# Two-layer conditioned network with state-space, Fourier and attention branches

A Trainium2 kernel in Tile, and a series of changes to it. Each change is traced through the code, then its result is given.

Each of the `DEPTH = 2` layers modulates normalized activations into high and low float32r parts, `hh` and `hl`, and `dense` streams weight blocks against them with three matmuls per product (`mm3`) into "pd" banks. `ada_first_gen` computes the layer-0 shift and scale from the Silu of `c` and `c_ctx`, while `x_gen` prepares the nine token tiles that `load_x` brings in. The state-space, Fourier and attention branches are Python generators that are interleaved, so all instructions share one code order and pass intermediates through DRAM tiles. In PSUM "pd" and "pt" have two slots each, "pv" has one, and "pa" is a single three-bank tile. Tracked reads and writes put the waits between engines and DMAs, and a tile takes its tag's slot at its first write, once an earlier tile has released it.

## The inputs

The reference program's inputs, by name, type and shape:

~~~text
x_prompt: float32 [1, 128, 1024]
x_sample: float32 [1, 1024, 1024]
cache_k: float32 [1, 2, 128, 2, 64]
cache_v: float32 [1, 2, 128, 2, 64]
state_ssm: float32 [1, 2, 2, 32, 64, 2]
c: float32 [1, 1024]
c_ctx: float32 [1024]
norm_g: float32 [2, 1024]
ada_w: float32 [2, 1024, 3072]
ada_b: float32 [2, 3072]
w_in: float32 [2, 1024, 3328]
ssm_a_re: float32 [2, 2, 32, 64]
ssm_a_im: float32 [2, 2, 32, 64]
ssm_log_dt: float32 [2, 2, 32]
ssm_b_re: float32 [2, 2, 32, 64, 16]
ssm_b_im: float32 [2, 2, 32, 64, 16]
ssm_c_re: float32 [2, 2, 32, 16, 64]
ssm_c_im: float32 [2, 2, 32, 16, 64]
ssm_d: float32 [2, 512]
glu_w: float32 [2, 512, 1024]
fnet_w: float32 [2, 512, 512]
q_gain: float32 [2, 64]
k_gain: float32 [2, 64]
w_branch: float32 [2, 3, 512, 1024]
merge_w: float32 [2, 1024, 3072]
merge_b: float32 [2, 3072]
w_out: float32 [2, 1024, 1024]
final_g: float32 [1024]
~~~

## The kernel

This version passes the check below. Parts that the changes do not touch are left out, as marked.

~~~python
import math
from contextlib import ExitStack, contextmanager
import numpy as np
import concourse.bass as bass
import concourse.tile as tile
from concourse import mybir
F = mybir.dt.float32
R = mybir.dt.float32r
AF = mybir.ActivationFunctionType
OP = mybir.AluOpType
AX = mybir.AxisListType
PSUM = bass.MemoryType.PSUM
DRAM = bass.MemoryType.DRAM
D = 1024
DEPTH = 2
SP = 128
SL = 1024
NT = SP + SL
BW = 512
KD = D // 128
HD = 64
NH = 8
NG = 32
SP_P = 16
NSTATE = 64
EPS = 1e-6
TS = [(0, 384), (384, 384), (768, 384)]
C_AIN, C_AG, C_FIN, C_FG, C_Q, C_KV, C_CG = 0, 512, 1024, 1536, 2048, 2560, 2816
TWO_PI = 2.0 * math.pi
MAGIC = 12582912.0
# ... lines 31 to 35 left out
def shape_constants():
# ... lines 37 to 61 left out
    col = np.tile(np.arange(64), SL // 64).astype(np.float32)
# ... lines 63 to 73 left out
    k["sel"] = np.tile(np.eye(2, dtype=np.float32), (2, 1))
    return k
PACE = (1, 1)
HGB = 3
HELD = 2
NA = 1
QT = 20
def drive(*gens):
    live = [[0.0, g, float(t)] for g, t in gens]
    while live:
        e = min(live, key=lambda x: x[0])
        try:
            e[0] += (next(e[1]) or 1.0) / e[2]
        except StopIteration:
            live.remove(e)
class Program:
    def __init__(self, ctx, tc, I, O, dbg=None):
        self.ctx, self.tc, self.nc, self.I, self.O, self.dbg = ctx, tc, tc.nc, I, O, dbg or {}
        self.perm = ctx.enter_context(tc.tile_pool(name="perm", bufs=1))
        self.ps = ctx.enter_context(tc.tile_pool(name="ps", bufs=1, space=PSUM))
        self.dp = ctx.enter_context(tc.tile_pool(name="dr", bufs=1, space=DRAM))
        self.hh, self.hl = {}, {}
    def sb(self, tag, shape, dtype=F, bufs=1, pool=None):
        return (pool or self.perm).tile(shape, dtype, name=tag, tag=tag, bufs=bufs)
    def jo(self):
        return self.sb("jo", [128, 384], bufs=3)
    def jt(self, src):
        t = self.sb("jt", [128, 384], bufs=3)
        self.dma(t, src)
        return t
    def pst(self, tag, shape=(128, 512), dtype=F):
        return self.ps.tile(list(shape), dtype, name=tag, tag=tag, bufs={"pd": 2, "pt": 2, "pv": 1, "pa": 1}[tag])
    def dma(self, out, in_):
        if in_.dtype == R:
            out, in_ = out.bitcast(F), in_.bitcast(F)
        return self.nc.sync.dma_start(out, in_)
# ... lines 110 to 113 left out
    def act(self, out, in_, func=AF.Copy, bias=None, scale=None, accum=None):
        kw = {}
        if bias is not None:
            kw["bias"] = bias
        if scale is not None:
            kw["scale"] = scale
        if accum is not None:
            kw["accum_out"] = accum
        return self.nc.scalar.activation(out, in_, func, **kw)
    def tt(self, out, a, b, op, e=None):
        return (e or self.nc.vector).tensor_tensor(out=out, in0=a, in1=b, op=op)
    def stt(self, out, a, s, b, op0, op1, e=None, accum=None):
        kw = {} if accum is None else {"accum_out": accum}
        return (e or self.nc.vector).scalar_tensor_tensor(out, a, s, b, op0=op0, op1=op1, **kw)
    def sub_pool(self, out, a, hi):
        return self.tt(out, a, hi.bitcast(F), OP.subtract, e=self.nc.gpsimd)
    def split_sb(self, hi, lo, src):
        self.act(hi, src)
        self.sub_pool(lo, src, hi)
    def split_ps(self, hi, lo, src):
        self.act(hi, src)
        self.tt(lo, src, hi.bitcast(F), OP.subtract)
    def mm3(self, out, w, x, first, last):
        self.mm(out, w[0], x[0], first, False)
        self.mm(out, w[0], x[1], False, False)
        self.mm(out, w[1], x[0], False, last)
    def mm(self, out, w, x, first=True, last=True, **kw):
        return self.nc.tensor.matmul(out, w, x, start=first, stop=last, **kw)
    def tr(self, out, in_, ident=None):
        i = self.ident if ident is None else ident
        n = in_.shape[0]
        return self.nc.tensor.transpose(out, in_, i[:n, :n])
    def setup(self):
        nc, I = self.nc, self.I
        self.ident = self.sb("ident", [128, 128])
        self.dma(self.ident, I["ident"])
        pdma = nc.gpsimd.dma_start
        self.ones = self.sb("ones", [128, 1])
        nc.vector.memset(self.ones, 1.0)
        self.fold = self.sb("fold", [128, 32])
        for i in range(4):
            nc.vector.tensor_copy(self.fold[32 * i:32 * i + 32], self.ident[32 * i:32 * i + 32, 32 * i:32 * i + 32])
        self.fold4 = self.sb("fold4", [128, 2], pool=self.xp)
        nc.vector.tensor_reduce(self.fold4, self.ident.rearrange("p (q c) -> p c q", c=32)[:, 0:2], axis=AX.X, op=OP.add)
        self.half9 = self.sb("half", [128, 9])
        nc.gpsimd.memset(self.half9, -0.5)
        self.half = self.half9[:, :8]
        self.fv = {}
        vecs = [[("c", I["c"][0], 8), ("c_ctx", I["c_ctx"], 8)], [("norm_g", I["norm_g"], 16), ("ada_b", I["ada_b"], 48), ("merge_b", I["merge_b"], 48)]]
        for i, vs in enumerate(vecs):
# ... lines 164 to 176 left out
            if i == 0:
                self.load_x(0, 3)
        self.mods = {}
        self.silp = self.sb("silp", [128, KD, 32], pool=self.xp)
        nc.gpsimd.memset(self.silp, 0.0)
        self.silc = self.sb("silc", [128, KD, 2])
        sc = self.silc
        self.act(sc[:, :, 0], self.fv["c_ctx", 0], AF.Silu)
        self.act(sc[:, :, 1], self.fv["c", 0], AF.Silu)
        nc.vector.tensor_copy(self.silp[:, :, 0:2], sc)
        self.hmb = []
        for l in range(DEPTH):
            t = self.sb(f"hmb{l}", [128, 24])
            nc.vector.tensor_scalar(t, self.fv["merge_b", l], 0.5, None, op0=OP.mult)
            self.hmb.append(t)
        self.dmask = self.sb("dmask", [128, 16])
        pdma(self.dmask, I["dmask"])
        self.identr = self.sb("identr", [128, 128], R)
        pdma(self.identr, I["ident"])
        self.xT_d = [self.dp.tile([D, NT], F, name=f"xTd{l}") for l in range(DEPTH)]
    def vec_cols(self, v):
# ... lines 198 to 215 left out
    def dense_start(self):
        self.blocks, self.units, self.uload, self.usplit, self.upos = [], [], {}, {}, 0
        self.nl = self.nsplit = 0
# ... lines 219 to 225 left out
    def dense_ahead(self, u, la=3, sa=1):
# ... lines 227 to 229 left out
        while self.nsplit < min(len(self.units), u + sa + 1):
            self.usplit[self.nsplit] = self.wsplit(*self.uload.pop(self.nsplit))
            self.nsplit += 1
    def dense(self, n):
        for _ in range(n):
            b = self.blocks.pop(0)
            u0 = b["u"][0]
            nk = b["nk"]
            if b.get("pre"):
                b["pre"]()
            js = b.get("js", (0, 1, 2))
            for j in js:
                w = TS[j][1]
                ps = self.pst("pd")
                for k in range(nk):
                    u = u0 + k // 4
                    if k % 4 == 0:
                        self.dense_ahead(u)
                    hi, lo = self.usplit[u]
                    self.mm3(ps[:, :w], (hi[:, k % 4], lo[:, k % 4]), b["rhs"](k, j), k == 0, k == nk - 1)
                    if k % 4 == 3 and k < nk - 1:
                        yield 4 * 3 * 163
                b["evac"](j, ps[:, :w])
                if j == js[-1]:
                    for u in b["u"]:
                        self.usplit.pop(u)
                yield 4 * 3 * 163
    def ada_alloc(self, l):
        if l not in self.mods:
            mod = self.sb(f"mod{l}", [128, 24, 2])
            A = self.sb(f"modA{l}", [128, 8, 2])
            self.mods[l] = dict(mod=mod, A=A, B=mod[:, 0:8], G=mod[:, 16:24])
    def ada_load(self, l, pool, bufs, o, k):
        st = self.sb("aw", [128, 2, 512], bufs=bufs, pool=pool)
        self.dma(st, self.I["ada_w"][l, 256 * k:256 * k + 256, 512 * o:512 * o + 512].rearrange("(a p) n -> p a n", p=128))
        return st
    def ada_first_gen(self, l, pool, parts):
# ... lines 267 to 269 left out
        def load(i):
            ld[i] = self.ada_load(l, pool, bufs, *units[i])
            if i % 4 == 3:
                for t in ((3,), (4, 5), (6,), (7, 8))[i // 4]:
                    self.load_x(t, t + 1)
        for i in range(bufs):
            load(i)
        pa = self.ps.tile([128, 3, 512], F, name="pa", tag="pa", bufs=1)
        for i, (o, k) in enumerate(units):
            ps = pa[:, i // 4 % 3]
            st = ld.pop(i)
            for h in range(2):
                q = 2 * (k % 2) + h
                self.mm(ps[32 * q:32 * q + 32], self.silp[:, 2 * k + h], st[:, h], k < 2, k >= 2, tile_position=(0, 32 * q))
            if i + bufs < len(units):
                load(i + bufs)
            if k == 3:
                row = self.sb("adarow", [128, 512], bufs=1, pool=pool)
                self.act(row, ps)
                pc = self.pst("pv")
                for b in range(4):
                    self.mm(pc[:, 2 * b:2 * b + 2], row[:, 128 * b:128 * b + 128], self.fold4)
                self.ada_out(l, o, pc)
                yield o
    def ada_out(self, l, o, pc):
        mod, A = self.mods[l]["mod"], self.mods[l]["A"]
        s = slice(4 * o, 4 * o + 4)
        pcv = pc[:, :8].rearrange("p (m c) -> p m c", c=2)
        self.tt(mod[:, s], pcv, self.fv["ada_b", l][:, s][:, :, None].to_broadcast([128, 4, 2]), OP.add)
        if o in (2, 3):
            g = slice(4 * (o - 2), 4 * (o - 2) + 4)
            self.stt(A[:, g], mod[:, s], 1.0, self.fv["norm_g", l][:, g][:, :, None].to_broadcast([128, 4, 2]), OP.add, OP.mult)
    def ada_side_gen(self, l, pool, parts, bufs=3):
# ... lines 303 to 331 left out
    def load_x(self, t0, t1):
        I = self.I
        if t0 == 0:
            self.xt3 = [self.sb(f"hl{j}", [128, KD, 384]).rearrange("p k n -> p (k n)").rearrange("p (t d) -> p t d", t=3) for j in range(3)]
            self.xtok = [self.xt3[t // 3][:, t % 3] for t in range(9)]
        for t in range(t0, t1):
            src = (I["x_prompt"][0] if t == 0 else I["x_sample"][0]).rearrange("(c s) d -> s c d", s=8)
            self.dma(self.xtok[t], src if t == 0 else src[t - 1])
    def x_gen(self, xT, ssq):
        scr = self.sb("hh2", [128, KD, 384]).rearrange("p k n -> p (k n)")
        for t in range(9):
# ... lines 343 to 358 left out
    def ssq_alloc(self):
        return [self.sb(f"ssq{j}", [128, 384], pool=self.np_) for j in range(3)]
# ... lines 361 to 380 left out
    def rstd_of(self, acc, j):
        ps = self.pst("pv")
        for i in range(3):
            self.mm(ps[:, i:i + 1], acc[j][:, 128 * i:128 * i + 128], self.ones)
        return self.rstd_cols(ps[:, :3], 3)
    def h_tiles(self, js=(0, 1, 2)):
        for j in js:
            self.hh[j] = self.sb(f"hh{j}", [128, KD, 384], R)
            self.hl[j] = self.sb(f"hl{j}", [128, KD, 384], R)
    def h_unit(self, l, j, k, x, rb, tmp):
        A, B = self.mods[l]["A"], self.mods[l]["B"]
        for (o, w, c) in (((0, 128, 0), (128, 256, 1)) if j == 0 else ((0, 384, 1),)):
            q = slice(o, o + w)
            if rb is None:
                self.nc.vector.tensor_scalar(tmp[:, q], x[:, q], A[:, k, c:c + 1], None, op0=OP.mult)
            else:
                self.stt(tmp[:, q], x[:, q], A[:, k, c:c + 1], rb[:, q], OP.mult, OP.mult)
            self.act(self.hh[j][:, k, q], tmp[:, q], AF.Identity, bias=B[:, k, c:c + 1])
            self.stt(self.hl[j][:, k, q], tmp[:, q], B[:, k, c:c + 1], self.hh[j][:, k, q].bitcast(F), OP.add, OP.subtract)
    def xr_tile(self):
        return self.sb("xr", [128, 384], bufs=3, pool=self.np_)
    def h_gen(self, l, xT, acc, js):
        for j in js:
            self.h_tiles((j,))
            r = self.rstd_of(acc, j)
            yield 4000
            rb = self.rstd_rows(r)
            for k in range(KD):
                self.h_unit(l, j, k, xT[:, k, 384 * j:384 * j + 384], rb, self.xr_tile())
                yield 900
    def rb_first(self, ssq, j):
        c = slice(3 * j, 3 * j + 3)
        self.tt(ssq[:, 0, c], ssq[:, 0, c], ssq[:, 1, c], OP.add)
        self.rb[j] = self.rstd_rows(self.rstd_cols(ssq[:, 0, c], 3), 3)
    def xr_first(self, xT, k):
        self.tt(self.xr0[:, k], xT[:, k, 0:384], self.rb[0], OP.mult)
    def h_first(self, xT, j, k):
        if j == 0:
            self.h_unit(0, j, k, self.xr0[:, k], None, self.xr_tile())
        else:
            self.h_unit(0, j, k, xT[:, k, 384 * j:384 * j + 384], self.rb[j], self.xr_tile())
    def rhs_h(self, k, j):
        return self.hh[j][:, k], self.hl[j][:, k]
    def colblk(self, w, c0, b, nk=8):
        return [w[512 * u:512 * u + 512, c0 + 128 * b:c0 + 128 * b + 128] for u in range(nk // 4)]
    def dma_rows(self, d, b, j, t, store):
        r = slice(128 * b, 128 * b + 128)
        if not isinstance(d, tuple):
            parts = [(d[r, 384 * j:384 * j + 384], t)]
        elif j == 0:
            parts = [(d[0][r], t[:, 0:128]), (d[1][r, 0:256], t[:, 128:384])]
        else:
            parts = [(d[1][r, 384 * j - 128:384 * j + 256], t)]
        for m, v in parts:
            self.dma(*((m, v) if store else (v, m)))
# ... lines 436 to 444 left out
    def ssm_setup_gen(self, l):
        nc, I, P = self.nc, self.I, self.gp
        V = nc.vector
        S = {}
        def small(n, shape=(128, 32), tmp=True):
            return self.sb("sst_" + n if tmp else "ss_" + n, list(shape), pool=P if tmp else self.ep if n == "EB" else self.sp)
        lam = {}
# ... lines 452 to 569 left out
    def u_load(self, a_d, o):
        U = self.sb("ssU", [128, 8, 145], bufs=2, pool=self.gp)
# ... lines 572 to 583 left out
    def state_gen(self, l, a_d):
# ... lines 585 to 590 left out
        for i in range(8):
# ... lines 592 to 599 left out
            BA = self.sb("ss_BA", [128, 2, 4, 128], bufs=1, pool=self.gp)
# ... lines 601 to 606 left out
            U = Us[i // 2]
            for q in range(4):
                g = g0 + q
                ps = self.pst("pv") if q % 2 else self.ps.tile([128, 3, 512], F, name="pa", tag="pa", bufs=1)[:, 0]
# ... lines 611 to 619 left out
    def scan_gen(self, l):
        S, H = self.S, self.H
        for k in range(128):
            n = 2 if k < 16 else 1
            if n == 2:
                cur, nxt = H[:, :, :, k:k + 18:17], H[:, :, :, k + 1:k + 19:17]
                AR = S["AR"][:, :, :, None].to_broadcast([128, 2, 32, 2])
                AI = S["AI"][:, :, :, None].to_broadcast([128, 2, 32, 2])
            else:
                cur, nxt = H[:, :, :, k + 17:k + 18], H[:, :, :, k + 18:k + 19]
                AR, AI = S["AR"][:, :, :, None], S["AI"][:, :, :, None]
# ... lines 631 to 638 left out
    def finals(self, l):
        H = self.H
# ... lines 641 to 648 left out
    def ssm_out_gen(self, l, a_d, y_d):
        nc, S, H = self.nc, self.S, self.H
        tp_d = self.dp.tile([8, 128, 8, 128], F, name=f"tpd{l}")
        Er, Ei = S["EC"][:, 0], S["EC"][:, 1]
        Cr, Cn = S["Cre"], S["Cim"]
        CK = self.sb("ss_CK", [128, 2, 4, 15, 16], pool=self.gp)
# ... lines 655 to 658 left out
        def coef_gen(i):
# ... lines 660 to 662 left out
            CA = self.sb("ss_CA", [128, 2, 4, 16, 8], bufs=3, pool=self.gp)
# ... lines 664 to 675 left out
        def toeplitz(i):
# ... lines 677 to 683 left out
            KV = self.sb("ss_KV", [128, 240], bufs=2, pool=self.gp)
# ... lines 685 to 690 left out
            T = self.sb("ss_TP", [128, 4, 16, 8], bufs=2, pool=self.gp)
# ... lines 692 to 700 left out
        def out_gen(i):
# ... lines 702 to 704 left out
            Y = self.Ys
            for q in range(4):
# ... lines 707 to 709 left out
                if q % 2 == 0:
                    pp = self.pst("pv") if q else self.ps.tile([128, 3, 512], F, name="pa", tag="pa", bufs=1)[:, 0]
# ... lines 712 to 738 left out
    def qkv_tables(self, l):
# ... lines 740 to 744 left out
        CG = self.sb("qk_CG", [128, 2, 8, 64], pool=P)
        SG = self.sb("qk_SG", [128, 2, 8, 64], pool=P)
# ... lines 747 to 755 left out
    def qkv_gen(self, l, qs_d, k_d, v_d, halves):
# ... lines 757 to 759 left out
        for half in halves:
            W = [[self.sb(f"qkW{u}{p}", [128, 4, 384], R, pool=P) for p in range(2)] for u in range(2)]
            def load(half, i):
                st = self.sb("jt", [128, 384], bufs=3)
                c0 = C_Q + 384 * (1 - half)
                self.dma(st, w[128 * i:128 * i + 128, c0:c0 + 384])
                self.qld.append(st)
# ... lines 767 to 792 left out
            def post2(t, ps, rs):
# ... lines 794 to 818 left out
                self.act(qt[:, :nq, 0], q3[:, :nq])
                self.tt(qt[:, :nq, 1], q3[:, :nq], qt[:, :nq, 0].bitcast(F), OP.subtract, e=None)
                if half == 0:
                    if t == 0:
                        nk_ = self.O[2][0, l].rearrange("(c s) k e -> s c (k e)", s=8)
                        nv_ = self.O[3][0, l].rearrange("(c s) k e -> s c (k e)", s=8)
                        for s in range(8):
                            self.dma(nk_[s], qr[16 * s:16 * s + 16, 128:256])
                            self.dma(nv_[s], vf[16 * s:16 * s + 16])
                    fin.append(self.k_split(q3[:, 2:4], t, k_d))
                def tail():
                    pa = self.ps.tile([128, 3, 512], R, name="pa", tag="pa", bufs=1)
                    fs = [f(pa[:, 2]) for f in fin]
                    for h in range(nq):
                        self.tr(pa[:, h // 4, 128 * (h % 4):128 * (h % 4) + 128], qt[:, h].rearrange("p a e -> p (a e)"), self.identr)
                    for f in fs:
                        f()
                    for h in range(0, nq, 4):
                        m = min(4, nq - h)
                        qo = self.sb("qk_qo", [128, 4, 128], R, bufs=2, pool=self.qp)
                        self.act(qo[:, :m], pa[:, h // 4, :128 * m].bitcast(F).rearrange("p (h n) -> p h n", n=128))
                        self.dma(qs_d[hq0 + h:hq0 + h + m, :, 128 * t:128 * t + 128].rearrange("h p n -> p h n"), qo[:, :m])
                return tail
            held = {}
            for t in range(10 if half else 12):
                if t == 7 and half == 0:
                    for i in range(3):
                        load(1, i)
                if t < 9:
                    j, o = t // 3, 128 * (t % 3)
# ... lines 849 to 872 left out
    def qtail_gen(self):
        for t in sorted(self.qtails):
            yield 1000
            self.qtails[t]()
# ... lines 877 to 882 left out
    def k_split(self, k3, t, k_d):
        P = self.gp
        kk = self.sb("qk_kk", [128, 2, 2, 2, 64], R, bufs=2, pool=P)
        kb = k3[:, :, None, :].to_broadcast([128, 2, 2, 64])
        self.act(kk[:, 0], kb)
        self.tt(kk[:, 1], kb, kk[:, 0].bitcast(F), OP.subtract)
        def tail(pT):
            for a in range(2):
                for kv in range(2):
                    self.tr(pT[:, 128 * (2 * kv + a):128 * (2 * kv + a) + 128], kk[:, a, kv].rearrange("p u e -> p (u e)"), self.identr)
            def out():
                ko = self.sb("qk_qo", [128, 4, 128], R, bufs=2, pool=self.qp)
                self.act(ko, pT.bitcast(F).rearrange("p (h n) -> p h n", n=128))
                self.dma(k_d[:, :, :, 128 * t:128 * t + 128].rearrange("k a p n -> p (k a) n"), ko)
            return out
        return tail
    def fnet_tables(self):
        self.dftl = [self.sb(f"fn_t{i}", [128, 4, 256], R, pool=self.gp) for i in range(4)]
        for i in range(4):
            self.nc.gpsimd.dma_start(self.dftl[i], self.I["dft_l"][i])
        self.dftc = self.sb("dftc", [128, 256], pool=self.gp)
        self.dma(self.dftc, self.I["dft_c"])
        self.dftp = self.sb("dftp", [128, 256], pool=self.gp)
        self.dma(self.dftp, self.I["dft_p"])
        self.alt = self.sb("fn_alt", [128, 1025], pool=self.gp)
        self.dma(self.alt, self.I["alt"].to_broadcast([128, 1025]))
    def fnet_gen(self, l, f_d, zf):
        nc, P = self.nc, self.gp
        V = nc.vector
        for g in range(4):
            X = self.sb("fn_X", [128, NT], bufs=2, pool=P)
            self.dma(X, f_d[128 * g:128 * g + 128, :])
            EO = self.sb("fn_EO", [128, 1028], bufs=1, pool=P)
            E, O = EO[:, 0:514], EO[:, 514:1028]
            for T, op in ((E, OP.add), (O, OP.subtract)):
                self.tt(T[:, 0:384], X[:, 256:640], X[:, 1151:767:-1], op)
                self.tt(T[:, 385:448], X[:, 129:192], X[:, 255:192:-1], op)
                self.tt(T[:, 449:513], X[:, 640:704], X[:, 767:703:-1], op)
            self.act(E[:, 384:449:64], X[:, 128:193:64])
            V.memset(O[:, 384:449:64], 0.0)
            scr = self.sb("fn_s", [128, 513], bufs=1, pool=P)
            self.stt(scr, E[:, 0:513], 1.0, self.alt[:, 0:513], OP.mult, OP.mult, accum=E[:, 513:514])
            GF = self.sb("fn_G", [128, 4, 256], bufs=1, pool=P)
            for a, T in ((0, E), (1, O)):
                t4 = T[:, 0:384].rearrange("p (s h c) -> p s h c", s=3, h=2)
                lo = bass.AP(tensor=T.tensor, offset=T.offset + 384, ap=[list(T.ap[0]), [65, 2], [1, 32]])
                hi = bass.AP(tensor=T.tensor, offset=T.offset + 448, ap=[list(T.ap[0]), [64, 2], [-1, 32]])
                for par in range(2):
                    self.tt(GF[:, 2 * a + par, 0:192].rearrange("p (s c) -> p s c", s=3), t4[:, :, 0], t4[:, :, 1],
                            OP.subtract if par else OP.add)
                    self.tt(GF[:, 2 * a + par, 192:256].rearrange("p (s c) -> p s c", s=2), lo, hi,
                            OP.subtract if par != a else OP.add)
            V.tensor_copy(GF[:, 3, 192:193], O[:, 416:417])
            yield 500
            AB = self.sb("fn_AB", [128, 2, 8, 128], R, bufs=1, pool=P)
            for a in range(2):
                ps = self.pst("pt")
                for k in range(4):
                    self.mm(ps[:, 128 * k:128 * k + 128], GF[:, 2 * a + k // 2, 128 * (k % 2):128 * (k % 2) + 128], self.dftc[:, 128 * a:128 * a + 128])
                p3 = ps.rearrange("p (k n) -> p k n", n=128)
                self.split_ps(AB[:, 0, 4 * a:4 * a + 4], AB[:, 1, 4 * a:4 * a + 4], p3)
                yield 2 * 218
            p2 = self.pst("pv")
            self.mm(p2[:, 0:2], self.dftc[:, 0:128], E[:, 416:514:97])
            self.mm(p2[:, 128:384], X[:, 0:128], self.dftc)
            c2 = self.sb("fn_c2", [128, 2], bufs=2, pool=P)
            self.act(c2, p2[:, 0:2])
            ABp = self.sb("fn_ABp", [128, 256], bufs=1, pool=P)
            self.act(ABp, p2[:, 128:384])
            yield 600
            pq = self.ps.tile([128, 3, 512], F, name="pa", tag="pa", bufs=1)
            for a in range(2):
                for par in range(2):
                    out = pq[:, a].rearrange("p (b h n) -> p b h n", b=2, h=2)[:, :, 1 - par]
                    for k in (2 * par, 2 * par + 1):
                        self.mm3(out, (AB[:, 0, 4 * a + k], AB[:, 1, 4 * a + k]), (self.dftl[2 * a][:, k], self.dftl[2 * a + 1][:, k]), k % 2 == 0, k % 2 == 1)
                    yield 6 * 109
            for a in range(2):
                self.mm(pq[:, 2, 0:128], ABp[:, 128 * a:128 * a + 128], self.dftp[:, 128 * a:128 * a + 128], a == 0, a == 1)
            Z = self.sb("fn_X", [128, NT], bufs=2, pool=P)
            Q = self.sb("fn_Q", [128, 512], bufs=1, pool=P)
            self.act(Q, pq[:, 1])
            Pp = self.sb("fn_s", [128, 513], bufs=1, pool=P)[:, 0:512]
            self.stt(Pp, self.alt[:, 513:1025], c2[:, 0:1], pq[:, 0], OP.mult, OP.add)
            self.act(Z[:, 0:128], pq[:, 2, 0:128])
            self.tt(Z[:, 256:640], Pp[:, 0:384], Q[:, 0:384], OP.subtract)
            self.tt(Z[:, 1151:767:-1], Pp[:, 0:384], Q[:, 0:384], OP.add)
            self.tt(Z[:, 128:192], Pp[:, 384:448], Q[:, 384:448], OP.subtract)
            self.tt(Z[:, 255:192:-1], Pp[:, 385:448], Q[:, 385:448], OP.add)
            self.tt(Z[:, 640:704], Pp[:, 448:512], Q[:, 448:512], OP.subtract)
# ... lines 973 to 979 left out
    def softmax(self, src, n, P):
        nc, G = self.nc, self.gp
        mx = self.sb("at_mx", [128, 4], bufs=4, pool=G)
        m3 = len(src.shape) == 3
        nc.vector.tensor_reduce(out=mx[:, 0:1], in_=src, axis=AX.XY if m3 else AX.X, op=OP.max, negate=True)
        dst = P[:, :n].rearrange("p (a b) -> p a b", a=3) if m3 else P[:, :n]
        self.act(dst, src, AF.Exp, bias=mx[:, 0:1], accum=mx[:, 1:2])
        nc.vector.reciprocal(mx[:, 2:3], mx[:, 1:2])
        nc.vector.tensor_scalar(P[:, :n], P[:, :n], mx[:, 2:3], None, op0=OP.mult)
    def pv_out(self, pv, n, dst):
        t = self.sb("at_t", [64, 256], bufs=1, pool=self.gp)
        self.act(t[:, :n], pv[64:128, :n])
        self.tt(dst, pv[0:64, :n], t[:, :n], OP.add)
    def attn_gen(self, l, qs_d, k_d, v_d, sgc_d, zc_d):
        nc, G = self.nc, self.gp
        KV, Q, Y, PT = {}, {}, {}, {}
# ... lines 996 to 1001 left out
        def load_v(kv):
            KV["v", kv] = self.sb("at_V", [128, 9, 128], R, pool=G)
            for c0, c1 in ((0, 5), (5, 9)):
                self.dma(KV["v", kv][:, c0:c1], v_d[kv, :, 1 + c0:1 + c1])
                yield 1
        def load_q(h):
            Q[h] = self.sb("at_Q", [128, SL], R, bufs=2, pool=G)
            for c in (0, 512):
                self.dma(Q[h][:, c:c + 512], qs_d[h, :, SP + c:SP + c + 512])
                yield 1
        def scores(i):
            h, s = i
            K = KV["k", h // 4]
            ps = self.ps.tile([128, 3, 512], F, name="pa", tag="pa", bufs=1)
            for j in range(3):
                for a in range(2):
                    self.mm(ps[:, j, :384], Q[h][:, 128 * s:128 + 128 * s], K[:, a, 384 * j:384 + 384 * j], a == 0, a == 1)
            P = self.sb("at_P", [128, 1152], bufs=2, pool=G)
            self.softmax(ps[:, :, :384], 1152, P)
            return P
        def trans(i, P):
            h, s = i
            if s % 2 == 0:
                PT[h, s // 2] = [self.sb(f"at_PT{a}", [128, 9, 256], R, pool=G) for a in range(2)]
            T = PT[h, s // 2]
            c = 128 * (s % 2)
            for b in range(0, 9, 3):
                pt = self.pst("pv" if b == 6 else "pt")
                for k in range(3):
                    self.tr(pt[:, 128 * k:128 * k + 128], P[:, 128 * (b + k):128 * (b + k) + 128])
                self.split_ps(T[0][:, b:b + 3, c:c + 128], T[1][:, b:b + 3, c:c + 128], pt[:, :384].rearrange("p (k n) -> p k n", n=128))
        def pvm(h, p):
            T = PT.pop((h, p))
            Vt = KV["v", h // 4]
            pv = self.pst("pv")
            n = 0
            for a in range(2):
                for k in range(9):
                    self.mm(pv[:, :256], Vt[:, k], T[a][:, k], n == 0, n == 17)
                    n += 1
            self.pv_out(pv, 256, Y[h // 2][64 * (h % 2):64 * (h % 2) + 64, 256 * p:256 + 256 * p])
        def prompt():
            kp = self.sb("at_Kp", [128, 2, 2, 128], R, pool=G)
            self.dma(kp, k_d[:, :, :, 0:SP].rearrange("k a p n -> p (k a) n"))
            qp = self.sb("at_Q", [128, SL], R, bufs=2, pool=G)
            self.dma(qp.rearrange("p (h n) -> p h n", h=NH), qs_d[:, :, 0:SP].rearrange("h p n -> p h n"))
            vp = self.sb("at_Vp", [128, 2, 128], R, pool=G)
            self.dma(vp, v_d[:, :, 0].rearrange("k p c -> p k c"))
            sg = self.sb("at_Yp", [128, 4, 128], bufs=2, pool=G)
            self.dma(sg, sgc_d[:, 0:SP].rearrange("(b p) n -> p b n", p=128))
            yield 5
            k, q = load_k(0), load_q(0)
            yield from self.some(k, 2)
            ps = self.ps.tile([128, 3, 512], F, name="pa", tag="pa", bufs=1)
            for h in range(NH):
                for a in range(2):
                    self.mm(ps[:, h // 4, 128 * (h % 4):128 * (h % 4) + 128], qp[:, 128 * h:128 * h + 128], kp[:, h // 4, a], a == 0, a == 1)
            src = ps[:, 0:2].rearrange("p a (h n) -> p (a h) n", n=128)
            mx = self.sb("at_mp", [128, 3, NH], pool=G)
            nc.vector.tensor_reduce(out=mx[:, 0], in_=src, axis=AX.X, op=OP.max, negate=True)
            P = self.sb("at_P", [128, 1152], bufs=2, pool=G)
            P3 = P[:, 0:SL].rearrange("p (h n) -> p h n", n=128)
            for h in range(NH):
                self.act(P3[:, h], src[:, h], AF.Exp, bias=mx[:, 0, h:h + 1], accum=mx[:, 1, h:h + 1])
            nc.vector.reciprocal(mx[:, 2], mx[:, 1])
            self.tt(P3, P3, mx[:, 2][:, :, None].to_broadcast([128, NH, 128]), OP.mult)
            yield from k
            yield from q
            yield from step(0)
            v = load_v(0)
            T = [self.sb(f"at_PT{a}", [128, 9, 256], R, pool=G).rearrange("p k n -> p (k n)") for a in range(2)]
            for q in range(2):
                pt = self.pst("pt")
                for k in range(4):
                    self.tr(pt[:, 128 * k:128 * k + 128], P3[:, 4 * q + k])
                c = slice(512 * q, 512 * q + 512)
                self.split_ps(T[0][:, c], T[1][:, c], pt)
            yield from v
            y = self.sb("at_Yp", [128, 4, 128], bufs=2, pool=G)
            for q in range(2):
                pv = self.pst("pv")
                for a in range(2):
                    self.mm(pv, vp[:, q], T[a][:, 512 * q:512 * q + 512], a == 0, a == 1)
                for u in range(2):
                    t = self.sb("at_t", [64, 256], bufs=1, pool=G)
                    self.act(t, pv[64:128, 256 * u:256 * u + 256])
                    for e in range(2):
                        self.tt(y[64 * e:64 * e + 64, 2 * q + u], pv[0:64, 256 * u + 128 * e:256 * u + 128 * e + 128], t[:, 128 * e:128 * e + 128], OP.add)
            self.tt(y, y, sg, OP.mult)
            self.dma(zc_d[:, 0:SP].rearrange("(b p) n -> p b n", p=128), y)
        def finish(hb):
            y = Y.pop(hb)
# ... lines 1094 to 1103 left out
        def step(x):
            if x < n:
                h, s = items[x]
                if x == 32:
                    self.run_all(load_k(1))
                if x == 34:
                    self.run_all(load_v(1))
                if s == 2 and h % 2 == 0:
                    Y[h // 2] = self.sb("at_Y", [128, SL], bufs=1, pool=G)
                if s == 2 and h + 1 < NH:
                    self.run_all(load_q(h + 1))
                Ps[x] = scores(items[x])
            if 1 <= x <= n:
                trans(items[x - 1], Ps.pop(x - 1))
            yield PACE[x % 2]
            if x >= 2 and x % 2 == 0:
                h, s = items[x - 2]
                pvm(h, s // 2)
                if h % 2 == 1 and s == 6:
                    finish(h // 2)
        yield from prompt()
        for x in range(1, n + 1):
            yield from step(x)
    def zload_gen(self, z_d, zf, dve=True, held=0):
        ld = []
        def split():
            j, b, t = ld.pop(0)
            s = slice(384 * j, 384 * j + 384)
            self.act(zf[:, 0, b, s], t)
            self.tt(zf[:, 1, b, s], t, zf[:, 0, b, s].bitcast(F), OP.subtract, e=None if dve else self.nc.gpsimd)
        for j in range(3):
            for b in range(4):
                t = self.sb(("jt", "jo")[b % 2], [128, 384], bufs=3)
                self.dma_rows(z_d, b, j, t, False)
                ld.append((j, b, t))
                if held == 0:
                    split()
                elif len(ld) == held:
                    yield 1
                    while ld:
                        split()
            if held == 0:
                yield 1
        while ld:
            split()
    @contextmanager
    def pool(self, attr, l, sfx=""):
        with self.tc.tile_pool(name=f"{attr}{sfx}{l}", bufs=1) as p:
            setattr(self, attr, p)
            yield
    def run_all(self, g):
        for _ in g:
            pass
    def some(self, g, n):
        for _ in range(n):
            yield next(g)
    def beside(self, a, b, n):
        for _ in a:
            yield from self.some(b, n)
        yield from b
    def run_some(self, g, n):
        for _ in range(n):
            next(g, None)
# ... lines 1167 to 1170 left out
    def layer(self, l, cs):
        nc, I = self.nc, self.I
        w_in = I["w_in"][l]
        dt_ = lambda n, shape, ty=F: self.dp.tile(list(shape), ty, name=f"{n}{l}")
# ... lines 1175 to 1181 left out
        self.dense_start()
        def zrhs(zf):
            return lambda k, j: (zf()[:, 0, k, 384 * j:384 * j + 384], zf()[:, 1, k, 384 * j:384 * j + 384])
        zt = {}
        def rows(d, b, j):
            return d[128 * b:128 * b + 128, 384 * j:384 * j + 384]
        def th_tile(tag="th", bufs=3):
            return self.sb(tag, [128, 384], bufs=bufs, pool=self.gp)
        def glu_blocks():
# ... lines 1191 to 1193 left out
                def evb(j, ps, th=th):
                    th[j] = th_tile()
                    self.act(th[j], ps, AF.Tanh, scale=0.5)
# ... lines 1197 to 1213 left out
                def ev(j, ps, b=b, sg=sg):
                    o = self.jo()
                    self.tt(o, ps, sg.pop(j), OP.mult)
                    self.dma(rows(zb_d, b, j), o)
# ... lines 1218 to 1220 left out
            def ev(j, ps):
                t = self.jo() if "d" in th else th_tile("thc", 24) if n == 2 else th_tile()
                self.act(t, ps, AF.Tanh, bias=self.hmb[l][:, 8 * n + b:8 * n + b + 1], scale=0.5)
                if "d" in th:
                    self.dma(rows(th["d"], b, j), t)
                else:
                    th[j] = t
            return dict(w=self.colblk(I["merge_w"][l], 1024 * n, b), nk=8, rhs=self.rhs_h, evac=ev)
        def proj_block(n, b, th, key):
            def ev(j, ps):
                if n == 1:
                    t = th_tile()
                    self.dma(t, rows(th["d"], b, j))
                else:
                    t = self.jt(rows(th["d"], b, j)) if "d" in th else th.pop(j)
                pt = self.jt(rows(t_d[n - 1], b, j)) if n > 0 else None
                o = self.jo()
                self.stt(o, t, 1.0, ps, OP.add, OP.mult)
                if n > 0:
                    self.tt(o, o, pt, OP.add)
                if n < 2:
                    self.dma(rows(t_d[n], b, j), o)
                else:
                    self.act(self.mh[j][:, b], o, scale=0.5)
                    self.stt(self.ml[j][:, b], o, 0.5, self.mh[j][:, b].bitcast(F), OP.mult, OP.subtract)
            return dict(w=self.colblk(I["w_branch"][l, n], 0, b, 4), nk=4, rhs=zrhs(lambda: zt[key]), evac=ev)
# ... lines 1247 to 1249 left out
        G = self.mods[l]["G"]
        nx = {}
        def out_blocks(js):
            out = []
            for b in range(8):
                def ev(j, ps, b=b):
# ... lines 1256 to 1262 left out
                    if l + 1 == DEPTH:
                        self.act(xo[:, b, s], xo[:, b, s], AF.Identity, scale=self.fgain[:, b:b + 1])
                        if j == 2:
                            if b == 0:
                                pa = self.ps.tile([128, 3, 512], F, name="pa", tag="pa", bufs=1)
# ... lines 1268 to 1298 left out
        with self.spool:
# ... lines 1300 to 1310 left out
            with self.pool("qp", l):
                with self.pool("gp", l, "q"):
# ... lines 1313 to 1316 left out
                    q = qkv()
                    self.run_some(q, 8)
                    drive((self.scan_gen(l), 103), (self.dense(12), 140))
                    drive((q, 78), (self.dense(2), 21))
                    self.finals(l)
                with self.pool("gp", l, "o"):
                    drive((self.dense(6), 12*6), (self.ssm_out_gen(l, a_d, y_d), 33), (self.qtail_gen(), QT))
        with self.pool("gp", l, "u"):
            zt["y"] = self.sb("A1", [128, 2, 4, NT], R)
            run(self.beside(self.zload_gen(y_d, zt["y"], True, 2), self.dense(1), 1))
            drive((self.dense(8), 47), (self.ada_side_gen(l, self.gp, (4, 5)), 6))
        with self.pool("gp", l, "f"):
            self.fnet_tables()
            zt["f"] = self.sb("A1", [128, 2, 4, NT], R)
            run(self.dense(1))
            drive((self.dense(3), 48), (self.fnet_gen(l, f_d, zt["f"]), 48))
        with self.pool("gp", l, "a"):
            def merges():
                yield from self.dense(5)
                zt["a"] = self.sb("A1", [128, 2, 4, NT], R)
                yield from self.beside(self.zload_gen(za_d, zt["a"], False, HELD), self.dense(1), NA)
# ... lines 1338 to 1358 left out
        self.np_ = cs.enter_context(self.tc.tile_pool(name=f"np{l}", bufs=1))
        if l + 1 == DEPTH:
            self.xp = cs.enter_context(self.tc.tile_pool(name="xp2", bufs=1))
# ... lines 1362 to 1380 left out
        return nx["x"], nx["acc"]
    def final_gen(self, xT, acc, js):
        nc = self.nc
        yp = self.O[0][0].rearrange("(c s) d -> s c d", s=8)
# ... lines 1385 to 1408 left out
    def run(self):
        self.open_ssm(0)
        with ExitStack() as cs:
            self.np_ = cs.enter_context(self.tc.tile_pool(name="np", bufs=1))
            self.xp = cs.enter_context(self.tc.tile_pool(name="xp", bufs=1))
            self.setup()
            self.xT0 = xT = self.sb("A1", [128, KD, NT])
            ssq = self.sb("ssqt", [128, 2, 9], pool=self.xp)
            self.rb = {}
            self.xr0 = self.sb("xr0", [128, KD, 384], pool=self.xp)
            ada = self.ada_first_gen(0, self.xp, (2, 0, 3, 1))
            xg = self.x_gen(xT, ssq)
            self.run_some(xg, 6)
            self.h_tiles((0,))
            self.rb_first(ssq, 0)
            for k in range(KD):
                self.xr_first(xT, k)
            next(ada)
            self.run_some(xg, 2)
            next(ada)
            self.run_some(xg, 4)
            self.h_tiles((1,))
            self.rb_first(ssq, 1)
            for j in range(2):
                for k in range(4):
                    self.h_first(xT, j, k)
            next(ada)
            self.run_some(xg, 2)
            next(ada)
            for k in range(4, 8):
                self.h_first(xT, 0, k)
            self.run_all(xg)
            self.run_all(ada)
            self.h_tiles((2,))
            self.rb_first(ssq, 2)
            for k in range(4, 8):
                self.h_first(xT, 1, k)
            for k in range(KD):
                self.h_first(xT, 2, k)
        for l in range(DEPTH):
            for j in range(3):
                self.debug(f"hh{l}", self.hh[j].bitcast(F), (slice(None), slice(None), slice(384 * j, 384 * j + 384)))
            with ExitStack() as cs:
                xT, acc = self.layer(l, cs)
                if l + 1 < DEPTH:
                    self.run_all(self.h_gen(l + 1, xT, acc, (2,)))
                else:
                    self.run_all(self.final_gen(xT, acc, (2,)))
_INS = ["x_prompt", "x_sample", "cache_k", "cache_v", "state_ssm", "c", "c_ctx", "norm_g", "ada_w", "ada_b", "w_in",
        "ssm_a_re", "ssm_a_im", "ssm_log_dt", "ssm_b_re", "ssm_b_im", "ssm_c_re", "ssm_c_im", "ssm_d", "glu_w", "fnet_w",
        "q_gain", "k_gain", "w_branch", "merge_w", "merge_b", "w_out", "final_g"]
_OUTS = [(1, 128, 1024), (1, 1024, 1024), (1, 2, 128, 2, 64), (1, 2, 128, 2, 64), (1, 2, 2, 32, 64, 2)]
def kernel(**inputs):
# ... lines 1462 to 1467 left out
    for n, a in named:
        arrays[f"in_{n}_dram"] = a
        I[n.removeprefix("k_") if n.startswith("k_") and n not in _INS else n] = nc.dram_tensor(
            f"in_{n}_dram", a.shape, mybir.dt.from_np(a.dtype), kind="ExternalInput").ap()
    O = [nc.dram_tensor(f"out_{i}_dram", s, F, kind="ExternalOutput").ap() for i, s in enumerate(_OUTS)]
# ... lines 1473 to 1477 left out
~~~

## The check

Each version is built for the chip and then run in the instruction-level simulator with its race detector on. The run must end, and the outputs must be finite and agree with the reference within bounds. A version can fail by a data race (a PSUM bank conflict among them), a semaphore race, a deadlock, NaN or inf, wrong values, a read of memory that it has not written, or a refusal by the build. The simulator fills memory that was never written with NaN and refuses most reads of bytes that still belong to an earlier tile. Tile gives a tile its slot at its first write; tiles of one tag take their slots in the order in which the code first writes them, while other ready work may be reordered; a deadlock over slots is found when the kernel is built.

## Change 1, to the kernel above

This one passes the check and is taken as given; a later change starts from it.

~~~diff
--- before.py
+++ after.py
@@ -400,6 +400,7 @@
     def xr_tile(self):
         return self.sb("xr", [128, 384], bufs=3, pool=self.np_)
     def h_gen(self, l, xT, acc, js):
+        yield 4000
         for j in js:
             self.h_tiles((j,))
             r = self.rstd_of(acc, j)
@@ -827,16 +828,20 @@
                             self.dma(nv_[s], vf[16 * s:16 * s + 16])
                     fin.append(self.k_split(q3[:, 2:4], t, k_d))
                 def tail():
-                    pa = self.ps.tile([128, 3, 512], R, name="pa", tag="pa", bufs=1)
-                    fs = [f(pa[:, 2]) for f in fin]
+                    if t % 3 == 0:
+                        self.qpa = self.ps.tile([128, 3, 512], R, name="pa", tag="pa", bufs=1)
+                    pa = self.qpa[:, t % 3]
+                    pv = self.pst("pv", dtype=R)
+                    fs = [f(pa) for f in fin]
+                    bank = lambda h: (pv if half == 0 or h >= 4 else pa)
                     for h in range(nq):
-                        self.tr(pa[:, h // 4, 128 * (h % 4):128 * (h % 4) + 128], qt[:, h].rearrange("p a e -> p (a e)"), self.identr)
+                        self.tr(bank(h)[:, 128 * (h % 4):128 * (h % 4) + 128], qt[:, h].rearrange("p a e -> p (a e)"), self.identr)
                     for f in fs:
                         f()
                     for h in range(0, nq, 4):
                         m = min(4, nq - h)
                         qo = self.sb("qk_qo", [128, 4, 128], R, bufs=2, pool=self.qp)
-                        self.act(qo[:, :m], pa[:, h // 4, :128 * m].bitcast(F).rearrange("p (h n) -> p h n", n=128))
+                        self.act(qo[:, :m], bank(h)[:, :128 * m].bitcast(F).rearrange("p (h n) -> p h n", n=128))
                         self.dma(qs_d[hq0 + h:hq0 + h + m, :, 128 * t:128 * t + 128].rearrange("h p n -> p h n"), qo[:, :m])
                 return tail
             held = {}
@@ -909,10 +914,12 @@
     def fnet_gen(self, l, f_d, zf):
         nc, P = self.nc, self.gp
         V = nc.vector
-        for g in range(4):
-            X = self.sb("fn_X", [128, NT], bufs=2, pool=P)
+        def load(g):
+            X = self.sb("fn_X", [128, NT], bufs=3, pool=P)
             self.dma(X, f_d[128 * g:128 * g + 128, :])
-            EO = self.sb("fn_EO", [128, 1028], bufs=1, pool=P)
+            return X
+        def sums(X):
+            EO = self.sb("fn_EO", [128, 1028], bufs=2, pool=P)
             E, O = EO[:, 0:514], EO[:, 514:1028]
             for T, op in ((E, OP.add), (O, OP.subtract)):
                 self.tt(T[:, 0:384], X[:, 256:640], X[:, 1151:767:-1], op)
@@ -920,9 +927,11 @@
                 self.tt(T[:, 449:513], X[:, 640:704], X[:, 767:703:-1], op)
             self.act(E[:, 384:449:64], X[:, 128:193:64])
             V.memset(O[:, 384:449:64], 0.0)
-            scr = self.sb("fn_s", [128, 513], bufs=1, pool=P)
+            scr = self.sb("fn_r", [128, 513], bufs=1, pool=P)
             self.stt(scr, E[:, 0:513], 1.0, self.alt[:, 0:513], OP.mult, OP.mult, accum=E[:, 513:514])
-            GF = self.sb("fn_G", [128, 4, 256], bufs=1, pool=P)
+            return E, O
+        def parities(E, O):
+            GF = self.sb("fn_G", [128, 4, 256], bufs=2, pool=P)
             for a, T in ((0, E), (1, O)):
                 t4 = T[:, 0:384].rearrange("p (s h c) -> p s h c", s=3, h=2)
                 lo = bass.AP(tensor=T.tensor, offset=T.offset + 384, ap=[list(T.ap[0]), [65, 2], [1, 32]])
@@ -933,7 +942,16 @@
                     self.tt(GF[:, 2 * a + par, 192:256].rearrange("p (s c) -> p s c", s=2), lo, hi,
                             OP.subtract if par != a else OP.add)
             V.tensor_copy(GF[:, 3, 192:193], O[:, 416:417])
-            yield 500
+            return GF
+        nX = load(0)
+        nE, nO = sums(nX)
+        yield 500
+        nG = parities(nE, nO)
+        yield 1500
+        for g in range(4):
+            X, E, GF = nX, nE, nG
+            if g < 3:
+                nX = load(g + 1)
             AB = self.sb("fn_AB", [128, 2, 8, 128], R, bufs=1, pool=P)
             for a in range(2):
                 ps = self.pst("pt")
@@ -949,6 +967,8 @@
             self.act(c2, p2[:, 0:2])
             ABp = self.sb("fn_ABp", [128, 256], bufs=1, pool=P)
             self.act(ABp, p2[:, 128:384])
+            if g < 3:
+                nE, nO = sums(nX)
             yield 600
             pq = self.ps.tile([128, 3, 512], F, name="pa", tag="pa", bufs=1)
             for a in range(2):
@@ -957,9 +977,11 @@
                     for k in (2 * par, 2 * par + 1):
                         self.mm3(out, (AB[:, 0, 4 * a + k], AB[:, 1, 4 * a + k]), (self.dftl[2 * a][:, k], self.dftl[2 * a + 1][:, k]), k % 2 == 0, k % 2 == 1)
                     yield 6 * 109
+            if g < 3:
+                nG = parities(nE, nO)
             for a in range(2):
                 self.mm(pq[:, 2, 0:128], ABp[:, 128 * a:128 * a + 128], self.dftp[:, 128 * a:128 * a + 128], a == 0, a == 1)
-            Z = self.sb("fn_X", [128, NT], bufs=2, pool=P)
+            Z = self.sb("fn_X", [128, NT], bufs=3, pool=P)
             Q = self.sb("fn_Q", [128, 512], bufs=1, pool=P)
             self.act(Q, pq[:, 1])
             Pp = self.sb("fn_s", [128, 513], bufs=1, pool=P)[:, 0:512]
@@ -1146,6 +1168,21 @@
                 yield 1
         while ld:
             split()
+    def zload_landed(self, z_d, zf, tag):
+        ts = []
+        for j in range(3):
+            for b in range(4):
+                t = self.sb(tag, [128, 384], bufs=12, pool=self.gp)
+                self.dma_rows(z_d, b, j, t, False)
+                ts.append((j, b, t))
+        for _ in range(3):
+            yield 1
+        for i, (j, b, t) in enumerate(ts):
+            s = slice(384 * j, 384 * j + 384)
+            self.act(zf[:, 0, b, s], t)
+            self.tt(zf[:, 1, b, s], t, zf[:, 0, b, s].bitcast(F), OP.subtract)
+            if i % 4 == 3:
+                yield 1
     @contextmanager
     def pool(self, attr, l, sfx=""):
         with self.tc.tile_pool(name=f"{attr}{sfx}{l}", bufs=1) as p:
@@ -1323,7 +1360,7 @@
                     drive((self.dense(6), 12*6), (self.ssm_out_gen(l, a_d, y_d), 33), (self.qtail_gen(), QT))
         with self.pool("gp", l, "u"):
             zt["y"] = self.sb("A1", [128, 2, 4, NT], R)
-            run(self.beside(self.zload_gen(y_d, zt["y"], True, 2), self.dense(1), 1))
+            run(self.beside(self.zload_landed(y_d, zt["y"], "yl"), self.dense(1), 1))
             drive((self.dense(8), 47), (self.ada_side_gen(l, self.gp, (4, 5)), 6))
         with self.pool("gp", l, "f"):
             self.fnet_tables()
~~~

## Change 2, on top of change 1

~~~diff
--- before.py
+++ after.py
@@ -270,7 +270,7 @@
         def load(i):
             ld[i] = self.ada_load(l, pool, bufs, *units[i])
             if i % 4 == 3:
-                for t in ((3,), (4, 5), (6,), (7, 8))[i // 4]:
+                for t in ((3,), (4, 5), (), (6, 7, 8))[i // 4]:
                     self.load_x(t, t + 1)
         for i in range(bufs):
             load(i)
@@ -284,12 +284,13 @@
             if i + bufs < len(units):
                 load(i + bufs)
             if k == 3:
-                row = self.sb("adarow", [128, 512], bufs=1, pool=pool)
-                self.act(row, ps)
-                pc = self.pst("pv")
-                for b in range(4):
-                    self.mm(pc[:, 2 * b:2 * b + 2], row[:, 128 * b:128 * b + 128], self.fold4)
-                self.ada_out(l, o, pc)
+                with self.tc.high_priority():
+                    row = self.sb("adarow", [128, 512], bufs=1, pool=pool)
+                    self.act(row, ps)
+                    pc = self.pst("pv")
+                    for b in range(4):
+                        self.mm(pc[:, 2 * b:2 * b + 2], row[:, 128 * b:128 * b + 128], self.fold4)
+                    self.ada_out(l, o, pc)
                 yield o
     def ada_out(self, l, o, pc):
         mod, A = self.mods[l]["mod"], self.mods[l]["A"]
@@ -1466,19 +1467,22 @@
             self.run_some(xg, 4)
             self.h_tiles((1,))
             self.rb_first(ssq, 1)
-            for j in range(2):
-                for k in range(4):
-                    self.h_first(xT, j, k)
+            for k in range(4):
+                self.h_first(xT, 0, k)
             next(ada)
-            self.run_some(xg, 2)
+            for k in range(2):
+                self.h_first(xT, 1, k)
             next(ada)
-            for k in range(4, 8):
-                self.h_first(xT, 0, k)
+            with self.tc.high_priority():
+                for k in range(4, 8):
+                    self.h_first(xT, 0, k)
+            self.run_all(ada)
+            for k in range(2, 5):
+                self.h_first(xT, 1, k)
             self.run_all(xg)
-            self.run_all(ada)
             self.h_tiles((2,))
             self.rb_first(ssq, 2)
-            for k in range(4, 8):
+            for k in range(5, 8):
                 self.h_first(xT, 1, k)
             for k in range(KD):
                 self.h_first(xT, 2, k)
~~~

The change moves the load of x tile 6 later, reorders the first `h_first` calls around `ada` and `xg`, and puts the ada output and four `h_first` calls under `high_priority`. Two things are to be checked: whether every `xtok`, `A` and `B` read follows its write in code order, and whether the prioritized "adarow", "pv" and "xr" tiles can always get their slots.

`load(11)` now issues no x tile and `load(15)` issues 6, 7 and 8. Every unit takes its weights with `st = ld.pop(i)`, so `run_all(ada)` cannot end before `load(15)` has run, and `run_all(xg)`, which covers tiles 6 to 8, stands below it. The parts come as 2, 0, 3, 1: the first two `next(ada)` write `A[:, 0:4]` and `B[:, 0:4]`, the other two `A[:, 4:8]` and `B[:, 4:8]`. Before the fourth only k = 0 to 3 is used. The loads and reads of tiles 0 to 5 keep their order. Every read follows its write.

"adarow" and "pv" have one slot each, and each such tile is written and last read inside one prioritized block, closed before `yield o`. "xr" has three slots, and each tile is read only within its own `h_unit`. Priority leaves first-write order within a tag alone, so the tile of `h_first(xT, 0, k)` at k = 4 follows the two of j = 1. Those need `self.rb[1]`, `A`, `B` and "hh1"/"hl1", all from earlier code. Each slot wait points backward in the code, so no circle forms.

Verdict: it passes the check.

Result: the version passed the check.

## Change 3, to the kernel above

~~~diff
--- before.py
+++ after.py
@@ -183,7 +183,6 @@
         sc = self.silc
         self.act(sc[:, :, 0], self.fv["c_ctx", 0], AF.Silu)
         self.act(sc[:, :, 1], self.fv["c", 0], AF.Silu)
-        nc.vector.tensor_copy(self.silp[:, :, 0:2], sc)
         self.hmb = []
         for l in range(DEPTH):
             t = self.sb(f"hmb{l}", [128, 24])
~~~

The change removes the copy of `self.silc` into the first two columns of `self.silp`, leaving the zero memset of `self.silp` and both Silu activations in place. Two things are to be checked: whether `self.silp` holds the Silu columns when `ada_first_gen` uses it in its matmuls, and whether every other modulation path, such as `ada_side_gen`, gets its Silu values from `self.silc`.

`nc.gpsimd.memset(self.silp, 0.0)` clears all 8 × 32 columns of `self.silp`, and the deleted line was the printed line that put the Silu columns into 0:2. `ada_first_gen` passes `self.silp[:, 2 * k + h]` as the stationary operand of every matmul over `st[:, h]`, so each of those products is zero. `row` and `pc` are then zero, and `ada_out` leaves `mod` equal to `ada_b` alone, in both the prompt and the sample column. Parts (2, 0, 3, 1) are all of layer 0's `A` and `B`.

Both activations still write `sc[:, :, 0]` and `sc[:, :, 1]`; the diff removes a reader of `self.silc` and no writer, so a path that takes `self.silc` keeps its values. That does not reach `A` and `B` of layer 0.

Everything stays written and finite, so nothing stops the run. `h_unit` scales and shifts all 1152 tokens without the dependence on `c` and `c_ctx`. Every branch reads those `hh` and `hl` tiles, so all five outputs carry wrong values.

Verdict: it gives wrong values.

Result: the version gave wrong values.

~~~text
output 0 (1, 128, 1024): relative error 1.246e+00 (under 2e-2 is asked for); farthest at (0, 32, 606): 24.26140785217285 for -13.02425765991211
output 1 (1, 1024, 1024): relative error 1.279e+00 (under 2e-2 is asked for); farthest at (0, 294, 882): 12.095118522644043 for -31.999523162841797
output 2 (1, 2, 128, 2, 64): relative error 8.484e-01 (under 2e-2 is asked for); farthest at (0, 1, 124, 1, 35): -9.303349494934082 for 6.5524139404296875
output 3 (1, 2, 128, 2, 64): relative error 8.449e-01 (under 2e-2 is asked for); farthest at (0, 1, 45, 1, 34): -4.454566955566406 for 12.018426895141602
output 4 (1, 2, 2, 32, 64, 2): relative error 8.156e-01 (under 2e-2 is asked for); farthest at (0, 1, 1, 1, 1, 1): 0.640878438949585 for -0.38226956129074097
~~~

## Change 4, on top of change 2

~~~diff
--- before.py
+++ after.py
@@ -1010,7 +1010,7 @@
         nc.vector.reciprocal(mx[:, 2:3], mx[:, 1:2])
         nc.vector.tensor_scalar(P[:, :n], P[:, :n], mx[:, 2:3], None, op0=OP.mult)
     def pv_out(self, pv, n, dst):
-        t = self.sb("at_t", [64, 256], bufs=1, pool=self.gp)
+        t = self.sb("at_t", [128, 256], bufs=1, pool=self.gp)[0:64]
         self.act(t[:, :n], pv[64:128, :n])
         self.tt(dst, pv[0:64, :n], t[:, :n], OP.add)
     def attn_gen(self, l, qs_d, k_d, v_d, sgc_d, zc_d):
@@ -1032,13 +1032,20 @@
             for c in (0, 512):
                 self.dma(Q[h][:, c:c + 512], qs_d[h, :, SP + c:SP + c + 512])
                 yield 1
+        def load_q2(h, i):
+            Q[h, i] = self.sb("at_Q2", [128, 512], R, bufs=2, pool=G)
+            self.dma(Q[h, i][64:128], qs_d[h, 0:64, SP + 512 * i:SP + 512 * i + 512])
         def scores(i):
             h, s = i
             K = KV["k", h // 4]
             ps = self.ps.tile([128, 3, 512], F, name="pa", tag="pa", bufs=1)
             for j in range(3):
-                for a in range(2):
-                    self.mm(ps[:, j, :384], Q[h][:, 128 * s:128 + 128 * s], K[:, a, 384 * j:384 + 384 * j], a == 0, a == 1)
+                self.mm(ps[:, j, :384], Q[h][:, 128 * s:128 + 128 * s], K[:, 0, 384 * j:384 + 384 * j], True, False)
+            Q2, c = Q[h, s // 4], 128 * (s % 4)
+            lo = (Q[h][0:64, 128 * s:128 + 128 * s], K[0:64, 1], (0, 0))
+            hi = (Q2[64:128, c:c + 128], K[64:128, 1], (64, 0))
+            for j, (w, k, pos) in enumerate((lo, hi, lo)):
+                self.mm(ps[:, j, :384], w, k[:, 384 * j:384 + 384 * j], False, True, tile_position=pos)
             P = self.sb("at_P", [128, 1152], bufs=2, pool=G)
             self.softmax(ps[:, :, :384], 1152, P)
             return P
@@ -1068,7 +1075,7 @@
             self.dma(kp, k_d[:, :, :, 0:SP].rearrange("k a p n -> p (k a) n"))
             qp = self.sb("at_Q", [128, SL], R, bufs=2, pool=G)
             self.dma(qp.rearrange("p (h n) -> p h n", h=NH), qs_d[:, :, 0:SP].rearrange("h p n -> p h n"))
-            vp = self.sb("at_Vp", [128, 2, 128], R, pool=G)
+            vp = self.sb("at_t", [128, 256], pool=G).rearrange("p (k c) -> p k c", k=2).bitcast(R)
             self.dma(vp, v_d[:, :, 0].rearrange("k p c -> p k c"))
             sg = self.sb("at_Yp", [128, 4, 128], bufs=2, pool=G)
             self.dma(sg, sgc_d[:, 0:SP].rearrange("(b p) n -> p b n", p=128))
@@ -1090,6 +1097,7 @@
             self.tt(P3, P3, mx[:, 2][:, :, None].to_broadcast([128, NH, 128]), OP.mult)
             yield from k
             yield from q
+            load_q2(0, 0)
             yield from step(0)
             v = load_v(0)
             T = [self.sb(f"at_PT{a}", [128, 9, 256], R, pool=G).rearrange("p k n -> p (k n)") for a in range(2)]
@@ -1106,7 +1114,7 @@
                 for a in range(2):
                     self.mm(pv, vp[:, q], T[a][:, 512 * q:512 * q + 512], a == 0, a == 1)
                 for u in range(2):
-                    t = self.sb("at_t", [64, 256], bufs=1, pool=G)
+                    t = self.sb("jo", [128, 384], bufs=3)[0:64, 0:256]
                     self.act(t, pv[64:128, 256 * u:256 * u + 256])
                     for e in range(2):
                         self.tt(y[64 * e:64 * e + 64, 2 * q + u], pv[0:64, 256 * u + 128 * e:256 * u + 128 * e + 128], t[:, 128 * e:128 * e + 128], OP.add)
@@ -1135,6 +1143,10 @@
                     Y[h // 2] = self.sb("at_Y", [128, SL], bufs=1, pool=G)
                 if s == 2 and h + 1 < NH:
                     self.run_all(load_q(h + 1))
+                if x > 0 and s == 5 and h + 1 < NH:
+                    load_q2(h + 1, 0)
+                if x > 0 and s == 1:
+                    load_q2(h, 1)
                 Ps[x] = scores(items[x])
             if 1 <= x <= n:
                 trans(items[x - 1], Ps.pop(x - 1))
@@ -1267,7 +1279,7 @@
         def proj_block(n, b, th, key):
             def ev(j, ps):
                 if n == 1:
-                    t = th_tile()
+                    t = th_tile(bufs=2)
                     self.dma(t, rows(th["d"], b, j))
                 else:
                     t = self.jt(rows(th["d"], b, j)) if "d" in th else th.pop(j)
~~~

The change computes the second score product in `scores` as 64-row tiled matmuls with a new "at_Q2" buffer, moves `vp` and a prompt temporary to "at_t" and "jo", and takes two "th" slots. Two things are to be checked: whether `Q2[64:128]` and `K[64:128, 1]` hold the operands that each score needs, and whether the shared "at_t" and "jo" slots are freed for every later writer.

`qt[:, :nq, 0]` is the high part of q, so rows 0:64 of `qs_d[h]` are high; `load_q2` copies them to `Q2[64:128]`. `k_split` broadcasts k over u, so both halves of `K[:, 1]` hold its low part. Each 64-row product is high q times low k, and only low times low goes, as in `mm3`. With two slots, the load at `s == 5` replaces a half last read at s = 3, and the one at `s == 1` a half last read at s = 7. The Trainium skill's PSUM page reports a collision when different row tiles of one tiling mode write one bank and quadrant; of the 64-row products, `lo` writes banks 0 and 2, `hi` only bank 1.

`vp` keeps the one "at_t" slot until the q = 1 matmuls. Before them only `step(0)` runs, which calls no `pvm`; the first `pv_out` is in `step(2)`. The four prompt temporaries use "jo", each read by two adds straight after its copy. With `n == 1` a "th" tile is loaded and read by one `stt` in the same `ev`, so two slots turn over.

Verdict: it passes the check.

Result: the version passed the check.

## Change 5, to the kernel above

~~~diff
--- before.py
+++ after.py
@@ -147,6 +147,7 @@
         nc, I = self.nc, self.I
         self.ident = self.sb("ident", [128, 128])
         self.dma(self.ident, I["ident"])
+        self.load_x(0, 3)
         pdma = nc.gpsimd.dma_start
         self.ones = self.sb("ones", [128, 1])
         nc.vector.memset(self.ones, 1.0)
~~~

The change adds a call `self.load_x(0, 3)` near the start of `setup`, right after the `ident` load, and keeps the existing call in the `vecs` loop. Two things are to be checked: whether the first call's "hl0" tile releases its slot to the tile of the second call, and whether `x_gen` reads, through `self.xtok`, only tiles whose loads were issued into them.

The added call has `t0 == 0`, so it makes three tiles, "hl0", "hl1" and "hl2", and starts three DMAs of 512 KiB, all into "hl0". Those DMAs read only the inputs, and no instruction reads this "hl0" tile. Its release therefore waits for its three writes and for nothing later in the code. The second call's "hl0" tile takes the single slot after that release. Its DMAs are held by the completion of the first three, which is the order the Trainium skill's page "DMA: Bandwidth & Descriptors" asks for, since a shared queue gives none. The first call's "hl1" and "hl2" tiles are never written, so they never take a slot.

The call in the `vecs` loop has `t0 == 0` too and rebinds `self.xt3` and `self.xtok`. It loads tiles 0 to 2 into the new "hl0"; `ada_first_gen` later loads 3 to 8 through the same rebound `self.xtok`. `x_gen` is created after `self.setup()` has returned, so it sees only this second set. The values are unchanged, at the cost of 1.5 MiB of repeated transfers.

Verdict: it passes the check.

Result: the version passed the check.
